# A change to a kernel

A Trainium2 kernel in raw Bass. Each change is traced through the code before it is run; then its result is given, and at the end why.

## The inputs

From the reference program:

~~~python
D_MODEL = 1024
BATCH = 1
SEQ = 256
DEPTH = 2
N_A = DEPTH // 2
N_B = DEPTH - N_A
LRU_WIDTH = D_MODEL
LRU_HEADS = 8
LRU_BLOCK = LRU_WIDTH // LRU_HEADS
LRU_CONV = 4
LRU_C = 8.0
N_HEADS = 8
HEAD_DIM = D_MODEL // N_HEADS
Q_BLOCK = 128
D_FF = 3 * D_MODEL
FFN_CONV = 3
DN_ALPHA = (2 * DEPTH) ** 0.25
DN_BETA = (8 * DEPTH) ** -0.25
LN_EPS = 1e-5
GRID_W = 64
CTX_LEN = 256
A_GROUPS = 4
A_GROUP_DIM = 128
A_WIDTH = A_GROUPS * A_GROUP_DIM
B_WIDTH = 512
CONV_WIDTH = 31
CONV_PAD = (CONV_WIDTH - 1) // 2
AB_IN = A_WIDTH + 2 * B_WIDTH
AB_MIX = A_WIDTH + B_WIDTH
C_HEADS = 4
C_KV_HEADS = 2
C_GROUP = C_HEADS // C_KV_HEADS
C_HEAD_DIM = 128
C_WIDTH = C_HEADS * C_HEAD_DIM
C_KV_WIDTH = C_KV_HEADS * C_HEAD_DIM
D_HEADS = 4
D_NOPE = 128
D_ROPE = 64
D_V = 128
Q_LORA = 384
KV_LORA = 256
D_WIDTH = D_HEADS * D_V
CD_IN = C_WIDTH + 2 * C_KV_WIDTH + Q_LORA + KV_LORA + D_ROPE
CD_MIX = C_WIDTH + D_WIDTH
ROPE_THETA = 10000.0
N_GROUPS = 4
EXPERTS_PER_GROUP = 8
TOP_K = 2
def setup_inputs(seed=0):
    out = dict(first_inputs(seed))
    for name, value in second_inputs(seed + 1).items():
        if name != "x":
            out[name + "_2"] = value
    return out
def setup_inputs(seed=0):
    import zlib
    import numpy as np
    out = dict(_drawn_inputs(seed))
    spreads = {}
    factors = {'lru_b_in': 3.617,
     'lru_conv_b': 4.266,
     'lru_b_gates': 8.0,
     'lru_b_out': 6.014,
     'ffn_conv_b': 6.565,
     'ctx_2': 3.014,
     'norm_mix_g_2': 3.889,
     'conv_b_2': 7.22,
     'conv_norm_g_2': 5.1,
     'q_norm_g_2': 8.0,
     'k_norm_g_2': 8.0,
     'cq_norm_g_2': 8.0,
     'ckv_norm_g_2': 8.0,
     'router_grp_b_2': 8.0,
     'router_exp_b_2': 5.64}
    for name, (base, spread) in spreads.items():
        noise = np.random.default_rng([zlib.crc32(name.encode()), seed]).standard_normal(out[name].shape)
        drawn = base * np.exp(spread * noise) if base else spread * noise
        out[name] = __import__('jax').numpy.asarray(drawn.astype(out[name].dtype))
    for name, factor in factors.items():
        out[name] = (out[name] * factor).astype(out[name].dtype)
    return out
~~~

## The kernel

This version passes the check below. Parts that the changes do not touch are left out, as marked.

~~~python
from contextlib import ExitStack
import numpy as np
import concourse.bass as bass
from concourse import mybir
ALU = mybir.AluOpType
ACT = mybir.ActivationFunctionType
AX = mybir.AxisListType
F32 = mybir.dt.float32
BF16 = mybir.dt.bfloat16
I32 = mybir.dt.int32
ds = bass.ds
P = 128
D = 1024
KT = D // P
S = 256
N2 = 2 * S
NH = 8
FF = 3 * D
CH = 512
# ... lines 20 to 22 left out
MSLOTS = 6
MOD_SLOT = 7
PAIRS = 7
# ... lines 26 to 29 left out
B = 64
NTOK = [2 * S, S]
NBLK = [2 * (((2 * n + NE * B) // B + 1) // 2) for n in NTOK]
# ... lines 33 to 67 left out
    for turn in range(NE // 2):
# ... lines 69 to 88 left out
    both = lambda a: a.reshape(2, P, S).transpose(1, 0, 2).reshape(P, 2 * S)
    put("cos_l", both(np.cos(ang)))
    put("sin_l", both(-np.sin(ang)))
    row, col = (l // GRID_W).astype(np.float32), (l % GRID_W).astype(np.float32)
# ... lines 93 to 121 left out
class Chain:
    def __init__(self, eng, sem):
        self.eng, self.sem, self.n, self.turn, self.per, self.start = eng, sem, 0, None, 0, 0
# ... lines 125 to 128 left out
    def wait(self, n):
# ... lines 130 to 136 left out
        self.turn, self.per, self.start = turn, per, self.n
    def end_loop(self, turns=None):
        assert self.n - self.start == self.per, (self.n - self.start, self.per)
        self.turn = None
        if turns is not None:
            self.n = self.start + self.per * turns
def build(nc, a):
    ctx = ExitStack()
    with ctx:
        def sb(name, shape, dt=F32):
            return ctx.enter_context(nc.sbuf_tensor(name, shape, dt))
        def sem(name):
            return ctx.enter_context(nc.semaphore(name))
# ... lines 150 to 152 left out
        X = sb("X", [P, KT, N2])
        H, S3 = (ring[:, MSLOTS + j, :].rearrange("p (k n) -> p k n", k=KT) for j in range(2))
        S1 = sb("S1", [P, KT, N2])
        S2 = sb("S2", [P, KT, N2])
# ... lines 157 to 159 left out
        modv = sb("modv", [P, 2, 48, 2])
        gsv = sb("gsv", [P, 4, KT, 2])
        cs = sb("cs", [P, 16])
        rw = sb("rw", [P, 2, KT, 36])
        rb = sb("rb", [1, 2, 36])
# ... lines 165 to 171 left out
        T = ctx.enter_context(nc.psum_tensor("T", [P, 8, 512], F32))
        def tabv(name, n, off=0, rows=P):
            return tab[0:rows, TAB[name] + off:TAB[name] + off + n]
        def vc(name, i=0, n=1):
            return vec[:, VEC[name] + i:VEC[name] + i + n]
        ident, ones = tabv("ident", P), tabv("ones", P)
        def flat(t):
            return t[:, :, :].rearrange("p a n -> p (a n)")
        def part(t, off, *dims):
            n = int(np.prod(dims))
            v = flat(t)[:, off:off + n]
            if len(dims) == 2:
                return v.rearrange("p (a b) -> p a b", a=dims[0])
            if len(dims) == 3:
                return v.rearrange("p (a b c) -> p a b c", a=dims[0], b=dims[1])
            return v
# ... lines 188 to 192 left out
        chunks, c0 = [], {}
# ... lines 194 to 222 left out
        def slot(c, k=KT, n=CH):
            return ring[:, slot_of[c], 0:k * n].rearrange("p (k n) -> p k n", k=k)
        def mslot(s, k=KT, n=CH):
            return ring[:, s, 0:k * n].rearrange("p (k n) -> p k n", k=k)
        w_landed = sems("w_landed", SLOTS)
        full, free = sems("bank_full", 4), sems("bank_free", 4)
# ... lines 229 to 235 stand in the diff
                        ("lgT1", 1), ("logit1", 1), ("rows1", 4), ("rank1", 2), ("comb1", 4)]:
            u0[name] = n_units
            n_units += n
        def bank(u, n=2 * S):
            return T[:, u % 4, 0:n]
        def pair(u):
            return T[:, u % 4, :].rearrange("p (a n) -> p a n", a=2)
        def take(pe, u):
            if u >= 4:
                pe.wait_ge(free[u % 4], u // 4)
        def got(eng, u):
            eng.wait_ge(full[u % 4], u // 4 + 1)
        def read(eng, u):
            eng.wait_ge(free[u % 4], u // 4 + 1)
# ... lines 250 to 255 left out
        last_unit = {}
        last_unit.update({
            c0["lru_in"] + j: (u0["lru_x"] + 2 * j + 1 if j < 2 else u0["lru_y1"] + 2 * j - 4) for j in range(4)})
        last_unit.update({c0["gates"]: u0["gates"] + 7})
        last_unit.update({c0["lru_out"] + j: u0["lru_out"] + 2 * j + 1 for j in range(2)})
# ... lines 261 to 267 stand in the diff
        last_unit.update({c0["out_cd"] + j: u0["out_cd"] + 2 * j + 1 for j in range(2)})
        s_const, s_tab, s_late, s_zero = sem("s_const"), sem("s_tab"), sem("s_late"), sem("s_zero")
        s_first = sems("s_first", 4)
        s_cs = sem("s_cs")
        s_sp = sem("s_sp")
        xbr_ready, a_ready = sem("xbr_ready"), sem("a_ready")
        m2_ready, mult_ready, hy_ready = sem("m2_ready"), sem("mult_ready"), sem("hy_ready")
        ln_src, ln_mean, ln_xc, ln_sq, ln_var = sem("ln_src"), sem("ln_mean"), sem("ln_xc"), sem("ln_sq"), sem("ln_var")
        ln_std, ln_nrm, x_ready = sem("ln_std"), sem("ln_nrm"), sem("x_ready")
        f_full, f_id, f_conv, f_gelu = sem("f_full"), sem("f_id"), sem("f_conv"), sem("f_gelu")
        g_ready, g_used = sem("g_ready"), sem("g_used")
        mod_acc_ready, mod_sum, mod_out = sem("mod_acc_ready"), sem("mod_sum"), sem("mod_out")
        f_gate, mod_red = sem("f_gate"), sem("mod_red")
# ... lines 281 to 287 stand in the diff
        act_own, dve_own = sem("act_own"), sem("dve_own")
        s_out = sem("s_out")
        r = {k: sem(k) for k in (
# ... lines 291 to 294 left out
        r["landed"] = {m: sem(f"landed{m}") for m in range(2, MSLOTS)}
        cd_sq, cd_qk, cd_n, cd_rot = sem("cd_sq"), sem("cd_qk"), sem("cd_n"), sem("cd_rot")
        so_a, so_m, so_e, so_n = sem("so_a"), sem("so_m"), sem("so_e"), sem("so_n")
        so_b, so_t, so_c, so_o = sem("so_b"), sem("so_t"), sem("so_c"), sem("so_o")
        spare_landed = sem("spare_landed")
        sc_done = (32 * PAIRS, 16 * (N_MIX + 1), 16 * (N_WIDE + 1))
        LATE, LATE_N = max(NBLK) + 2, max(NBLK) // 2 - 2 * PAIRS
        early_read, early_came = sem("early_read"), sems("early_came", 5)
        part_landed = sems("part_landed", 2)
        block = ctx.enter_context(nc.Block())
        N_CONST, N_LATE = 1, 5
        def head(n):
            return (n // 2, n % 2) if n < 8 else (4 + 2 * ((n - 8) // 4) + n % 2, (n - 8) // 2 % 2)
        def score(n):
            return T[:, 4 + n % 4, :]
        def soft_scale(n):
            return float(P) ** -0.5 if n < 8 else 192.0 ** -0.5
        def first_turn(eng, l):
            return 1 + eng.value_load(plan[0:1, 0, 0:1], min_val=NE // 2 - 1, max_val=NBLK[0] // 2 - 1) if l else 0
# ... lines 314 to 328 left out
        zw_at = [v[:, h, 0:CAUSAL] for v, n in ((part(H, 0, 4, 512), 4), (part(S3, 3072, 2, 512), 2),
                                                (part(S1, 0, 2, 512), 2)) for h in range(n)]
        Hx, Hc = part(H, 0, 8, S), part(H, 2048, 8, S)
        rs_ctx = std[:, 0, S:N2]
# ... lines 333 to 339 stand in the diff
        gwT, y_last = part(S1, 0, 512), part(S1, 3072, D)
        g0, g1 = part(H, 0, 4, D), part(S3, 0, 4, D)
        qk, vC, cq = part(S1, 0, 4, 512), part(S1, 2048, 4, 256), part(S1, 3072, 3, S)
# ... lines 343 to 350 left out
        def spare(c):
            if c == 0:
                return X[:, :, S:N2]
# ... lines 354 to 360 stand in the diff
            def released(c):
                for l in range(2):
                    t, j = divmod(c - c0[f"ffn{l}"], 5)
# ... lines 364 to 372 left out
                sp_.wait_ge(full[u % 4], u // 4 + 1)
            def static(c):
# ... lines 375 to 378 left out
                sp_.dma_start(slot(c, k, n), src).then_inc(w_landed[slot_of[c]], 16)
            def ffn(l):
# ... lines 381 to 385 left out
                def load(i, p, j):
# ... lines 387 to 390 left out
                    sp_.dma_start(slot(c, src.shape[1], src.shape[2]), src).then_inc(w_landed[slot_of[c]], 16)
# ... lines 392 to 417 left out
            def moe(l):
# ... lines 419 to 423 left out
                def load(m, w, at=None, sem_=None):
# ... lines 425 to 430 left out
                for m in (3, 4, 5, 2, 0, 1):
                    if l == 0 and m == 0:
                        u = u0["dft2"] + 3
                        sp_.wait_ge(full[u % 4], u // 4 + 1)
# ... lines 435 to 442 left out
                    load(m, weights[m % 3][l][m // 3:m // 3 + 1], sem_=even[m] if m < 2 else None)
                t0 = first_turn(sp_, l)
                if l == 1:
                    sp_.wait_ge(so_a, 16)
                    load_parts(0, 2, 3, part_home[1], part_landed[1])
                for j, u in ((1, (u0["out_ab"] + 7, None)[l]), (0, u0[f"rows{l}"] + 2 * TT[l] - 1)):
                    if u is None:
                        sp_.wait_ge(so_c, 16)
                    else:
                        sp_.wait_ge(full[u % 4], u // 4 + 1)
                    load(j, weights[j][l][2:3], MSLOTS + j, odd[j])
                def expert_of(i, s):
                    at = turn_of_layer(i, t0, l)
# ... lines 456 to 460 left out
                def gate_up_at(e, at, sems_):
                    for j in range(2):
                        load(j, weights[j][l][ds(e, 1)], at + j, sems_[j])
# ... lines 464 to 469 left out
                def refill_in_parts(n, e, at, sems_, read_all):
# ... lines 471 to 479 left out
                def turn(i, at, sems_, first_down=0, parts=(False, False), refill=True, ahead=None, nth_part=None):
                    if refill:
                        gate_up_at(expert_of(i + 1, 0), at, sems_)
                    a0, b0 = expert_of(i, 0), expert_of(i, 1)
                    if nth_part is not None:
                        refill_in_parts(nth_part, b0, 3, (r["landed"][3], r["landed"][4]), 2 * i + 2)
                    else:
                        gate_up(i, b0)
                    if parts[0]:
                        down_rest(i, 0, a0)
                    elif first_down is not None:
                        down(i, 0, a0 if first_down == 0 else expert_of(i + 1, 0))
                    if ahead is not None:
                        refill_in_parts(ahead, expert_of(i + 2, 0), *((MSLOTS, odd) if ahead == 2 else (0, even)), 2 * i + 3)
                    if parts[1]:
                        down_rest(i, 1, b0)
                    else:
                        down(i, 1, b0)
# ... lines 498 to 536 left out
            sp_.dma_start(slot(0)[:, :, half:CH], chunks[0][:, :, half:CH]).then_inc(w_landed[0], 16)
# ... lines 538 to 542 left out
            ffn(1)
            for c in range(c0["in_ab"], c0["in_cd"]): static(c)
            moe(0)
            for c in range(c0["in_cd"], len(chunks)): static(c)
            moe(1)
            for j in range(2):
                sp_.wait_ge(n_nrm, 8 * 4 + 4 * j + 4)
                sp_.dma_start(a["out"].rearrange("(k p) n -> p k n", p=P)[:, 4 * j:4 * j + 4, :],
                              H[:, 4 * j:4 * j + 4, 0:S]).then_inc(s_out, 16)
            sp_.wait_ge(s_out, 32)
        @block.tensor
        def _(pe):
            def landed(c):
                pe.wait_ge(w_landed[slot_of[c]], 16 * nth[c])
            def dense(c, n_tiles, rhs, u, width, k_tiles=KT, n=CH, m0=0, ready=None, each=None):
                w = slot(c, k_tiles, n)
                per = 512 // width
                for m in range(n_tiles):
                    if m % per == 0:
                        take(pe, u + m // per)
                    for k in range(k_tiles):
                        if m == 0 and ready is not None:
                            pe.wait_ge(ready[0], ready[1] + k + 1)
                        if m == 0 and each is not None:
                            each(k)
                        ins = pe.matmul(bank(u + m // per)[:, (m % per) * width:(m % per + 1) * width],
                                        w[:, k, (m0 + m) * P:(m0 + m + 1) * P], rhs(k),
                                        start=(k == 0), stop=(k == k_tiles - 1))
                    if m % per == per - 1 or m == n_tiles - 1:
                        ins.then_inc(full[(u + m // per) % 4], 1)
# ... lines 573 to 582 left out
            def keep_busy(n, bank_=5):
                for _ in range(n):
                    pe.matmul(T[:, bank_, :], zb[:, 0:P], zb[:, :], start=True, stop=True)
# ... lines 586 to 606 left out
            def layer_norm(i):
# ... lines 608 to 614 left out
                if i % 2 == 0:
                    for b in range(4):
                        ins = pe.matmul(T[:, 4 + b, :], zb[:, 0:P], zb[:, :], start=True, stop=False,
                                        skip_group_check=True)
# ... lines 619 to 670 left out
            def norm_sums(r, k_tiles=KT, n=N2, sq=S1, off=0):
                for k in range(k_tiles):
                    if k % 2 == 0:
                        pe.wait_ge(n_sq, nsq0[r] + k // 2 + 1)
                    ins = quarter_sums(sq[:, off + k, 0:n], n, k == 0, k == k_tiles - 1)
                ins.then_inc(n_ms, 1)
            def norm_spread(r, n=N2):
                pe.wait_ge(n_rs, r + 1)
                spread(n).then_inc(n_bc, 1)
            def norm(r, k_tiles=KT, n=N2, sq=S1, off=0):
                norm_sums(r, k_tiles, n, sq, off)
# ... lines 682 to 710 stand in the diff
                u = u0[f"rank{l}"]
                take(pe, u)
                pe.matmul(bank(u)[:, 0:tt * NE], tabv("before", P), rt[:, 0:tt * NE], start=True, stop=False,
                          skip_group_check=True)
# ... lines 715 to 717 left out
                ins.then_inc(full[u % 4], 1)
# ... lines 719 to 724 left out
                ins.then_inc(full[u % 4], 1)
# ... lines 726 to 738 left out
            def experts(l):
# ... lines 740 to 798 left out
                def down(i, s, elsewhere=False, home=0, last=True):
# ... lines 800 to 809 left out
                    for f in range(MJ):
                        off = (f % 2) * P + (f // 2) * B
                        for n in range(2):
                            out = T[n * B:(n + 1) * B, 4 + s, :]
                            w = (part_home[l] if f < home else wd)[:, f, n * 512:(n + 1) * 512]
                            if elsewhere:
                                at = 4 * (f % 2) + 2 * n
                                out, w = out.rearrange("p (a n) -> p a n", a=2), spare(f // 2)[:, at:at + 2, :]
# ... lines 818 to 826 stand in the diff
                up(t0, 0, 0, even, 1, in_parts=True)
                pe.wait_ge(r["planned"], l + 1)
                ql = final_turn(pe, l, 0)
                tl = t0 + ql
                in_front = (2 * PAIRS + 1) * l
                def turn(i, at, sems_, nth_, at1, sems1, nth1, elsewhere=False, homes=(0, 0), late=False, first=False,
                         down_early=False, came=(None, None), next_in_parts=False):
                    turn_hidden(i, 0)
                    if first:
                        up(i, 1, at1, sems1, nth1, in_parts=True)
                    turn_tokens(i + 1)
                    if not first:
                        up(i, 1, at1, sems1, nth1, in_parts=not late, came=came[0])
                    down(i, 0, elsewhere, homes[0])
                    turn_hidden(i, 1)
                    if down_early:
                        down(i, 1, home=homes[1])
                    if not late:
                        up(i + 1, 0, at, sems_, nth_, in_parts=next_in_parts, came=came[1])
                    if not down_early:
                        down(i, 1, home=homes[1])
                    if late:
                        up(i + 1, 0, at, sems_, nth_)
                def mixed_turn(i, at, sems_, nth_, nth1, wide=True, wide_next=True, came=None):
# ... lines 851 to 955 left out
            for j in range(2):
                landed(5 + j)
                dense(5 + j, 4, lambda k: kt8(hy, k), u0["lru_out"] + 2 * j, S,
                      ready=(hy_ready, 0) if j == 0 else None)
# ... lines 960 to 964 left out
            for what, h in att_order:
                u = att_u[what, h]
                if what in "kq":
                    if h % 2 == 0:
                        landed(c + "kq".index(what) + h)
                    dense(c + "kq".index(what) + h // 2 * 2, 2, lambda k: x1[:, k, :], u, S, m0=h % 2 * 2,
                          ready=(x_ready, 8) if (what, h) == ("k", 0) else None)
# ... lines 972 to 992 left out
                elif what == "b":
# ... lines 994 to 996 left out
                    ins = pe.matmul(bank(u)[:, S:CAUSAL], tabv("suffix", P), ll[:, S:CAUSAL], start=True, stop=True,
                                    skip_group_check=True)
                else:
                    ww = zw_at[h]
                    pe.matmul(bank(u, S), vv[:, 0, h * P:(h + 1) * P], ww[:, 0:S], start=True, stop=False,
                              skip_group_check=True)
# ... lines 1003 to 1049 left out
            for g in range(4):
# ... lines 1051 to 1053 left out
                for st in range(2):
# ... lines 1055 to 1059 left out
                    ins.then_inc(full[u % 4], 1)
            for g in range(4):
# ... lines 1062 to 1069 left out
                                        tabv("sin_l", S, t * S), start=False, stop=(t == 1))
                ins.then_inc(full[u % 4], 1)
            c, u = c0["out_ab"], u0["out_ab"]
# ... lines 1073 to 1106 stand in the diff
                if t % 2 == 0:
                    take(pe, u + 4 + t // 2)
                for k in range(KT):
                    ins = pe.matmul(pair(u + 4 + t // 2)[:, t % 2, :], H[:, k, t * P:(t + 1) * P],
                                    slot(c + 1)[:, k, 256:512], start=(k == 0), stop=(k == KT - 1))
                if t % 2 == 1:
                    ins.then_inc(full[(u + 4 + t // 2) % 4], 1)
            u = u0["ss_qk"]
            pe.wait_ge(cd_sq, 1)
            for j in range(4):
                take(pe, u + j)
                pe.matmul(bank(u + j), ones, cdsq[:, j, :], start=True, stop=True).then_inc(full[(u + j) % 4], 1)
# ... lines 1119 to 1124 left out
            for j in range(3):
# ... lines 1126 to 1128 left out
                pe.matmul(out, tabv("swap", P), rhs, start=True, stop=True).then_inc(full[(u + j) % 4], 1)
# ... lines 1130 to 1137 left out
            ins.then_inc(full[(u + 1) % 4], 1)
# ... lines 1139 to 1206 left out
            for t in range(4):
# ... lines 1208 to 1213 left out
                ins.then_inc(full[(u + t) % 4], 1)
# ... lines 1215 to 1244 left out
            weighted(15)
            pe.wait_ge(so_o, 16)
            for j in range(2):
# ... lines 1248 to 1258 stand in the diff
            A = nc.scalar.activation
            def ln_squares(i):
                nc.scalar.preload_act_table(ACT.Sqrt)
# ... lines 1262 to 1267 left out
            def ln_bias(i):
                for k in range(KT):
                    act.wait_ge(ln_nrm, 8 * i + k + 1)
                    A(x1[:, k, :], lns[:, k, :], ACT_F, bias=vc("ln_b", 8 * i + k)).then_inc(x_ready, 1)
# ... lines 1272 to 1290 left out
            def norm_squares(r, src, k_tiles=KT, n=N2, sq=S1, off=0, wait=None):
                for j in range(k_tiles // 2):
                    if wait is not None:
                        wait(2 * j + 1)
                    A(sq[:, off + 2 * j:off + 2 * j + 2, 0:n], src[:, 2 * j:2 * j + 2, 0:n],
                      ACT.Square).then_inc(n_sq, 1)
# ... lines 1297 to 1307 stand in the diff
            def norm(r, src, k_tiles=KT, n=N2, sq=S1, off=0, wait=None, shift=None, table=None):
                nc.scalar.preload_act_table(ACT.Sqrt)
                norm_squares(r, src, k_tiles, n, sq, off, wait)
                norm_root(r, k_tiles, n)
                if table is not None:
                    nc.scalar.preload_act_table(table)
                if shift is not None:
                    norm_shift(shift, n)
            def evac(u, out, n=512, rows=P, in_=None, scale=1.0, func=ACT_F, bias=0.0):
                got(act, u)
                A(out, bank(u, n)[0:rows, :] if in_ is None else in_, func, scale=scale, bias=bias)\
                    .then_inc(free[u % 4], 1)
# ... lines 1320 to 1327 stand in the diff
                act.wait_ge(r["ge"], l + 1)
                A(rt[:, 992:992 + 5 * tt], rt[:, 992:992 + 5 * tt], ACT.Exp).then_inc(r["gx"], 1)
            def experts(l):
# ... lines 1331 to 1376 left out
                def store(q, s):
# ... lines 1378 to 1384 left out
                    at = nc.s_assert_within(q, 2 * PAIRS, NBLK[l] // 2 - 1, skip_runtime_bounds_check_because=
# ... lines 1386 to 1395 left out
                def turn(q):
                    gate(t0 + q, 1)
                    hand_over(q, 0)
                    gate_next(q, False)
                    hand_over(q, 1)
# ... lines 1401 to 1519 left out
            act.wait_ge(u_zero, 1)
# ... lines 1521 to 1533 left out
            for m in range(4):
                got(act, ua + 4 + m)
                A(S1[:, 4 + m, 0:S], pair(ua + 4 + m)[:, 0, :], ACT.Sigmoid).then_inc(x_gate, 1)
# ... lines 1537 to 1544 left out
            for g in range(4):
                evac(u0["dft2"] + g, S1[:, g, :])
            norm(1, S3, 4, sq=S1, off=4, wait=lambda k: act.wait_ge(yc_ready, k + 1), table=ACT.Silu)
# ... lines 1548 to 1557 stand in the diff
            for j in range(2):
                evac(u + 2 + j, qk[:, 2 + j, :])
            read(act, u + 3)
            A(flat(S3)[:, 0:2048], flat(S1)[:, 0:2048], ACT.Square).then_inc(cd_sq, 1)
# ... lines 1562 to 1570 left out
            A(part(S3, 2048, 768), part(S1, 3072, 768), ACT.Square).then_inc(cd_sq, 1)
# ... lines 1572 to 1575 left out
            A(part(S3, 3072, 1024), part(S2, 0, 1024), ACT.Square).then_inc(cd_sq, 1)
# ... lines 1577 to 1598 left out
            for n in range(16):
                if n + 2 < 16:
                    powers(n + 2)
# ... lines 1602 to 1611 stand in the diff
            V = nc.vector
            STT = V.scalar_tensor_tensor
            def layer_norm(i):
# ... lines 1615 to 1625 left out
            def residual(units, i):
                for j, u in enumerate(units):
# ... lines 1628 to 1632 left out
                    ins.then_inc(free[u % 4], 1)
            def ffn(l):
# ... lines 1635 to 1677 left out
                def turn(i, p, nv, following):
# ... lines 1679 to 1760 left out
            def norm_rs(r, n=N2):
                dve.wait_ge(n_std, r + 1)
                V.reciprocal(std[:, 1, 0:n // 4], std[:, 0, 0:n // 4]).then_inc(n_rs, 1)
# ... lines 1764 to 1775 stand in the diff
                    src = bank(u)[:, v * S:(v + 1) * S] if half_ is None else pair(u)[:, half_, :]
                    ins = STT(out=X[:, k, v * S:(v + 1) * S], in0=src, scalar=modv[:, l, which * 8 + k, v:v + 1],
                              in1=X[:, k, v * S:(v + 1) * S], op0=ALU.mult, op1=ALU.add)
                return ins
            rel = rt[:, 720:728]
            def rows(l, turn, n):
                step = 4 // TT[l]
                for t in range(TT[l]):
# ... lines 1784 to 1786 left out
                    dve.wait_ge(r["oh_own"], (0 if turn is None else turn * 5) + (n + step * (t + 1)))
# ... lines 1788 to 1796 left out
            def route(l):
# ... lines 1798 to 1807 left out
                cnt, nb, ends, st = (rt[:, 752 + 32 * j:784 + 32 * j] for j in range(4))
                bc = lambda x, w: x.to_broadcast([P, tt, w])
                iota = lambda w: tab[:, TAB["iota"]:TAB["iota"] + w].unsqueeze(1).to_broadcast([P, tt, w])
                u = u0[f"logit{l}"]
                got(dve, u)
                lgp = bank(u, tt * 36).rearrange("p (t e) -> p t e", t=tt)
                G, E = lgp[:, :, 0:4], lg[:, :, 4:36]
                own(V.tensor_reduce(gm, G, AX.X, ALU.max))
                own(V.tensor_tensor(t4, G, bc(gm, 4), ALU.is_equal))
                own(STT(out=t4, in0=t4, scalar=-100.0, in1=iota(4), op0=ALU.mult, op1=ALU.add))
                own(V.tensor_reduce(gi_, t4, AX.X, ALU.min))
# ... lines 1819 to 1822 left out
                V.tensor_tensor(ge, G, bc(gm, 4), ALU.subtract).then_inc(free[u % 4], 1)
# ... lines 1824 to 1841 left out
                V.tensor_tensor(onehot[:, 0:tt, :].rearrange("p t (e j) -> p t e j", e=2),
                                tab[:, TAB["iota"] + 1:TAB["iota"] + 1 + B].unsqueeze(1).unsqueeze(1)
                                .to_broadcast([P, tt, 2, B]),
                                slot1.unsqueeze(3).to_broadcast([P, tt, 2, B]), ALU.is_equal).then_inc(r["oh"], 1)
# ... lines 1846 to 1851 left out
                V.tensor_copy(cnt, bank(u + 1, NE)).then_inc(free[(u + 1) % 4], 1)
                own.wait(n1)
                own.wait(n2)
                own(V.tensor_scalar(less, krow, kcol, None, ALU.is_lt))
                V.tensor_reduce(rcol, less, AX.X, ALU.add).then_inc(r["ranked"], 1)
                dve.wait_ge(r["ranked"], l + 1)
                V.tensor_scalar(eq, tabv("order", NE, 0, NE), rcol, None, ALU.is_equal)
                V.tensor_copy(rt[:, 544:544 + n], bank(u, n)).then_inc(free[u % 4], 1)
# ... lines 1860 to 1876 left out
                nx = nb_ - NE
                cmp_ = flat(S1)[0:1, 2048:2048 + nx * NE].rearrange("p (b e) -> p b e", b=nx)
                io = tab[0:1, TAB["iota"]:TAB["iota"] + nb_]
                fl = rt[0:1, 880:880 + nb_ + 1]
                for j in range(1, 3):
                    read(dve, u0[f"rows{l}"] + 2 * tt - j)
                n1 = own.mark(V.tensor_tensor(st, ends, nb, ALU.subtract))
                own(V.tensor_tensor(cmp_, ends[0:1, :].unsqueeze(1).to_broadcast([1, nx, NE]),
                                    io[:, 0:nx].unsqueeze(2).to_broadcast([1, nx, NE]), ALU.is_le))
                own(V.tensor_reduce(fl[:, NE + 1:nb_ + 1].unsqueeze(2), cmp_, AX.X, ALU.add))
                own.mark(V.tensor_scalar(fl[:, NE + 1:nb_ + 1], fl[:, NE + 1:nb_ + 1], float(NE - 1), None, ALU.min))
# ... lines 1888 to 1899 left out
                own.wait(n1)
            def places_of_tokens(l):
# ... lines 1902 to 1916 left out
                own.wait(n1)
                own.mark(V.tensor_reduce(gm, oh1, AX.X, ALU.add))
                own.wait(n2)
# ... lines 1920 to 1944 left out
            def experts(l):
# ... lines 1946 to 1957 left out
                def rows_in_y():
# ... lines 1959 to 1963 left out
                    for k in range(2):
                        at, kept, moved = rt[:, 688 + 4 * k:688 + 4 * k + tt], rt[:, 980:980 + tt], rt[:, 984:984 + tt]
# ... lines 1966 to 2114 left out
            def scales(l):
                for q in range(2 * l, 2 * l + 2):
                    w = q % 2
                    gain = vc(("norm_mix_g", "norm_ffn_g")[w], 8 * l, 8).unsqueeze(2).to_broadcast([P, 8, 2])
# ... lines 2119 to 2169 left out
            def taps(m, t, v0, v1):
# ... lines 2171 to 2174 left out
                else:
                    own.wait(last[m, v0])
# ... lines 2177 to 2205 left out
            dve.wait_ge(n_std, 2)
            V.reciprocal(std[:, 1, 0:P], std[:, 0, 0:P]).then_inc(n_rs, 1)
            dve.wait_ge(n_bc, 2)
# ... lines 2209 to 2223 stand in the diff
                    op0=ALU.mult, op1=ALU.mult))
            STT(out=part(S1, 1024, 1024), in0=part(S1, 1024, 1024), scalar=vc("k_g"), in1=part(S3, 1024, 1024),
# ... lines 2226 to 2228 left out
            for j in range(3):
# ... lines 2230 to 2235 left out
                ins.then_inc(free[(u + j) % 4], 1)
# ... lines 2237 to 2249 left out
            def scaled(j, out):
                u = u0["uq"] + j
                got(dve, u)
                V.tensor_tensor(out.rearrange("p (a n) -> p a n", a=2), pair(u),
                                std[:, 0:1, 0:S].to_broadcast([P, 2, S]), ALU.mult).then_inc(free[u % 4], 1)
# ... lines 2255 to 2271 left out
            V.tensor_tensor(t2, bank(u + 2, S), sin, ALU.mult).then_inc(free[(u + 2) % 4], 1)
            own(V.tensor_copy(kr[:, S:N2], bank(u + 1)[:, S:N2]))
            V.tensor_tensor(kr[:, 0:S], bank(u + 1, S), cos, ALU.mult).then_inc(free[(u + 1) % 4], 1)
# ... lines 2275 to 2305 left out
            for j in range(4):
                u = u0["out_cd"] + j
                got(dve, u)
# ... lines 2309 to 2319 stand in the diff
            for dst_, src in (
                (X[:, :, S:N2], a["ctxT"].rearrange("(k p) n -> p k n", p=P)),
                (rw[:, 0], a["router_w"][0].rearrange("(k p) n -> p k n", p=P)),
# ... lines 2323 to 2327 left out
            pool.memset(flat(S2)[:, 0:4 * 2 * (S + 2 * PADC)], 0.0).then_inc(u_zero, 1)
# ... lines 2329 to 2335 left out
            pool.dma_start(y_rows[NO_ROW:NO_ROW + P].rearrange("p (a n) -> p a n", n=CH // 2),
                           zv.unsqueeze(1).to_broadcast([P, 4, CH // 2])).then_inc(r["zeroed"], 16)
# ... lines 2338 to 2373 left out
def kernel(**inputs):
# ... lines 2375 to 2379 left out
    def tiles(v):
# ... lines 2381 to 2406 left out
~~~

## The check

Each version is built for the chip and then run in the instruction-level simulator with its race detector on. The run must end, and the outputs must be finite and agree with the reference within bounds. A version can fail by a data race, a semaphore race, a deadlock, NaN or inf, wrong values, a read of memory that it has not written, or a refusal by the build. The simulator fills memory that was never written with NaN and refuses most reads of bytes that still belong to an earlier tile. The race detector takes semaphore waits and drains, with what follows from them, as order. Queue order serves between TensorE's matmuls and transposes, except in the row-tile case below; on another engine it does not order a compute instruction's write after an earlier compute instruction's read, whatever the distance. It also counts as data races, when nothing orders them, two engines on one PSUM bank and 32-partition quadrant, reads included; two matmuls from different row tiles of one tiling mode into one bank and quadrant; and two Pool instructions in which different Q7 cores both read or both write the same 16 partitions, the cores being counted from each operand's start partition. A wait on an engine's compute instruction covers its earlier compute instructions. Most reads of SBUF or PSUM bytes last written under another tensor's name are refused, padding included.

## Change 1, to the kernel above

~~~diff
--- before.py
+++ after.py
@@ -229,7 +229,7 @@
         u0, n_units = {}, 0
         for name, n in [("lru_x", 4), ("lru_y0", 1), ("gates", 8), ("lru_y1", 3), ("lru_out", 4),
                         ("att", 12 + 3 * NH), ("attn_out", 4), ("in_ab", 12), ("dft1", 8), ("dft2", 4), ("out_ab", 8),
-                        ("lgT0", 1), ("logit0", 1), ("rows0", 8), ("rank0", 2), ("comb0", 8),
+                        ("rows_ctx", 4), ("lgT0", 1), ("logit0", 1), ("rows0", 4), ("rank0", 2), ("comb0", 8),
                         ("in_cd", 6), ("ss_qk", 4), ("in_cd2", 3), ("rope_c", 3), ("in_cd3", 2), ("ss", 2), ("uq", 3),
                         ("ukv_k", 4), ("rope_d", 3), ("ukv_v", 4),
                         ("out_cd", 4),
@@ -261,7 +261,7 @@
         last_unit.update({c0["kqv"] + j: att_u["kqkqvv"[j], (1, 1, 3, 3, 1, 3)[j]] for j in range(6)})
         last_unit.update({c0["attn_out"] + j: u0["attn_out"] + 2 * j + 1 for j in range(2)})
         last_unit.update({c0["in_ab"] + j: u0["in_ab"] + (7, 7, 11)[j] for j in range(3)})
-        last_unit.update({c0["out_ab"] + j: u0["out_ab"] + 4 * j + 3 for j in range(2)})
+        last_unit.update({c0["out_ab"] + j: u0["out_ab"] + 2 * j + 5 for j in range(2)})
         last_unit.update({c0["in_cd"] + j: (u0["in_cd"] + 1, u0["in_cd"] + 5, u0["in_cd2"] + 2, u0["in_cd3"] + 1)[j]
                           for j in range(4)})
         last_unit.update({c0["uq"]: u0["uq"] + 2, c0["ukv"]: u0["ukv_v"] + 3})
@@ -281,7 +281,7 @@
         at_ln, at_l, at_e, at_w0, at_w = sem("at_ln"), sem("at_l"), sem("at_e"), sem("at_w0"), sem("at_w")
         gs_ready = sem("gs_ready")
         c_sq, c_ms, c_std, c_nrm, c_ready = sem("c_sq"), sem("c_ms"), sem("c_std"), sem("c_nrm"), sem("c_ready")
-        u_zero, x_gate = sem("u_zero"), sem("x_gate")
+        u_zero, x_gate, lg_ctx = sem("u_zero"), sem("x_gate"), sem("lg_ctx")
         n_sq, n_ms, n_std, n_nrm, h_ready = sem("n_sq"), sem("n_ms"), sem("n_std"), sem("n_nrm"), sem("h_ready")
         ln_rs, ln_bc, n_rs, n_bc = sem("ln_rs"), sem("ln_bc"), sem("n_rs"), sem("n_bc")
         yc_ready, yn_ready, yb_ready = sem("yc_ready"), sem("yn_ready"), sem("yb_ready")
@@ -333,7 +333,8 @@
         U = part(S2, 0, 4, 2, S + 2 * PADC)
         fa = part(H, 0, 4, 4, 256)
         hrow = part(S2, 0, 4, D)
-        lgT = part(S1, 0, 512)[0:36, :]
+        lgT, lgT_ctx = part(S1, 0, S)[0:36, :], part(S1, 0, S)[B:B + 36, :]
+        row_sq = part(S1, 2048, 8, S)
         yb = part(S1, 3072, 2, 512)
         xgT, sg, hm, hT = part(S1, 0, 8, P), part(S1, 1024, 2, 256), part(S1, 1536, 2, 256), part(S1, 2048, 2, 256)
         onehot = part(S1, 2560, 4, P)
@@ -354,7 +355,7 @@
             return tab[:, TAB["dft_d"]:TAB["dft_d"] + 2 * D].rearrange("p (k n) -> p k n", n=S)
         part_home = (tabv("cos_l", D).rearrange("p (f n) -> p f n", f=1), part(S2, 2048, 2, D))
         TT = [NTOK[l] // P for l in range(2)]
-        nsq0 = [0, 4, 6, 10, 14, 18]
+        nsq0 = [0, 4, 6, 10, 14, 18, 22]
         ACT_F = ACT.Identity
         @block.sync
         def _(sp_):
@@ -682,29 +683,39 @@
                 keep_busy(6)
                 norm_spread(r, n)
                 keep_busy(6)
+            def rows_turned(u, j, v):
+                take(pe, u + j)
+                for k in range(4):
+                    t = 2 * v + j // 2
+                    ins = pe.transpose(bank(u + j)[:, k * P:(k + 1) * P],
+                                       H[:, 4 * (j % 2) + k, t * P:(t + 1) * P], ident)
+                ins.then_inc(full[(u + j) % 4], 1)
             def route(l):
                 tt = TT[l]
-                u, n = u0[f"lgT{l}"], tt * P
+                u = u0[f"lgT{l}"]
                 take(pe, u)
-                pe.matmul(bank(u, n)[0:36, :], rb[0:1, l, :], ones[0:1, 0:1].to_broadcast([1, n]), start=True, stop=False)
+                for v in range(tt // 2):
+                    pe.matmul(bank(u, S)[v * B:v * B + 36, :], rb[0:1, l, :], ones[0:1, 0:1].to_broadcast([1, S]),
+                              start=True, stop=False)
                 for k in range(KT):
-                    pe.wait_ge(h_ready, 16 * l + 8 + k + 1)
-                    ins = pe.matmul(bank(u, n)[0:36, :], rw[:, l, k, :], H[:, k, 0:n], start=False, stop=(k == KT - 1))
+                    pe.wait_ge(h_ready, 16 * (l + 1) + k + 1)
+                    for v in range(tt // 2):
+                        ins = pe.matmul(bank(u, S)[v * B:v * B + 36, :], rw[:, l, k, :], H[:, k, v * S:(v + 1) * S],
+                                        start=False, stop=(k == KT - 1))
                 ins.then_inc(full[u % 4], 1)
                 read(pe, u)
+                if l == 0:
+                    pe.wait_ge(lg_ctx, 1)
                 u = u0[f"logit{l}"]
                 take(pe, u)
                 for t in range(tt):
-                    ins = pe.transpose(bank(u)[:, t * 36:(t + 1) * 36], lgT[:, t * P:(t + 1) * P], ident[0:36, 0:36])
+                    at = t // 2 * B
+                    ins = pe.transpose(bank(u)[:, t * 36:(t + 1) * 36],
+                                       (lgT, lgT_ctx)[t // 2][:, (t % 2) * P:(t % 2 + 1) * P],
+                                       ident[at:at + 36, at:at + 36])
                 ins.then_inc(full[u % 4], 1)
-                for t in range(tt):
-                    for hf in range(2):
-                        u = u0[f"rows{l}"] + 2 * t + hf
-                        take(pe, u)
-                        for k in range(4):
-                            ins = pe.transpose(bank(u)[:, k * P:(k + 1) * P],
-                                               H[:, 4 * hf + k, t * P:(t + 1) * P], ident)
-                        ins.then_inc(full[u % 4], 1)
+                for j in range(4):
+                    rows_turned(u0[f"rows{l}"], j, 0)
                 keep_busy(8)
                 pe.wait_ge(r["m_ready"], l + 1)
                 m_ = rt[:, 0:tt * NE].rearrange("p (t e) -> p t e", t=tt)
@@ -818,9 +829,8 @@
                             ins = pe.matmul(out, hT[:, s, off:off + B], w, start=(f == 0), stop=(f == MJ - 1))
                     if last:
                         ins.then_inc(r["y_full"], 1)
-                for j in range(1, 5):
-                    if 2 * TT[l] >= j:
-                        read(pe, u0[f"rows{l}"] + 2 * TT[l] - j)
+                for j in range(4):
+                    read(pe, u0[f"rows{l}"] + j)
                 even, odd, second = r["a_even"][2 * l:2 * l + 2], r["a_odd"][2 * l:2 * l + 2], (r["landed"][3], r["landed"][4])
                 turn_tokens(t0, k_sort=(3, 6)[l])
                 sort_tables(l)
@@ -1073,34 +1083,52 @@
             landed(c)
             landed(c + 1)
             read(pe, u0["dft2"] + 3)
-            def out_ab(m, tiles):
-                for k in tiles:
-                    if k >= 4:
-                        pe.wait_ge(yb_ready, k - 3)
-                    rhs = S1[:, k, :] if k < 4 else S3[:, k - 4, :]
-                    ins = pe.matmul(bank(u + m), slot(c + m // 4)[:, k, (m % 4) * P:(m % 4 + 1) * P], rhs,
-                                    start=(k == 0), stop=(k == KT - 1))
+            def out_ab(j, v, tiles, alone):
+                for i in range(2):
+                    m = 2 * j + i
+                    for k in tiles:
+                        if k >= 4:
+                            pe.wait_ge(yb_ready, k - 3)
+                        rhs = (S1[:, k, :] if k < 4 else S3[:, k - 4, :])[:, v * S:(v + 1) * S]
+                        ins = pe.matmul(pair(u + 4 * (1 - v) + j)[:, i, :], slot(c + m // 4)[:, k, (m % 4) * P:(m % 4 + 1) * P],
+                                        rhs, start=(k == 0 and (alone or i == 0)), stop=(k == KT - 1),
+                                        skip_group_check=not alone)
                 return ins
-            for m in range(4):
-                take(pe, u + m)
-                out_ab(m, range(4))
-                if m == 1:
+            def out_of(j, v, tiles, alone):
+                out_ab(j, v, tiles, alone).then_inc(full[(u + 4 * (1 - v) + j) % 4], 1)
+            for j in range(4):
+                take(pe, u + j)
+                out_ab(j, 1, range(4), False)
+                if j == 1:
                     norm_sums(1, 4, sq=S1, off=4)
-                if m == 2:
+                if j == 2:
                     norm_spread(1)
-            for m in range(4):
-                out_ab(m, range(4, 8)).then_inc(full[(u + m) % 4], 1)
-            for m in range(4, 8):
-                take(pe, u + m)
-                out_ab(m, range(8)).then_inc(full[(u + m) % 4], 1)
-            norm(2, sq=S2)
+            for j in range(4):
+                out_of(j, 1, range(4, 8), False)
+            for j in range(4):
+                take(pe, u + 4 + j)
+                out_of(j, 0, range(8), True)
+                if j == 0:
+                    norm_sums(2, n=S, sq=row_sq)
+                if j == 1:
+                    norm_spread(2, n=S)
+            turn = lambda j: rows_turned(u0["rows_ctx"], j, 1)
+            pe.wait_ge(h_ready, 16)
+            turn(0)
+            turn(1)
+            norm_sums(3, n=S, sq=row_sq)
+            turn(2)
+            keep_busy(3)
+            norm_spread(3, n=S)
+            turn(3)
+            keep_busy(3)
             route(0)
             experts(0)
             combine(0)
-            norm(3, sq=S2)
+            norm(4, sq=S2)
             u, c = u0["in_cd"], c0["in_cd"]
             landed(c)
-            dense(c, 4, lambda k: H[:, k, 0:S], u, S, ready=(h_ready, 16))
+            dense(c, 4, lambda k: H[:, k, 0:S], u, S, ready=(h_ready, 24))
             landed(c + 1)
             dense(c + 1, 2, lambda k: H[:, k, :], u + 2, N2)
             for t in range(4):
@@ -1248,11 +1276,11 @@
                 c = c0["out_cd"] + j
                 landed(c)
                 dense(c, 4, lambda k: kt8(oo, k), u0["out_cd"] + 2 * j, S)
-            norm(4, n=S)
+            norm(5, n=S)
             route(1)
             experts(1)
             combine(1)
-            norm(5, n=S, sq=S2)
+            norm(6, n=S, sq=S2)
         @block.scalar
         def _(act):
             own = Chain(act, act_own)
@@ -1297,11 +1325,11 @@
             def norm_root(r, k_tiles=KT, n=N2):
                 act.wait_ge(n_ms, r + 1)
                 A(std[:, 0, 0:n // 4], T[:, 7, 0:n // 4], ACT.Sqrt, scale=1.0 / (k_tiles * P), bias=RMS_EPS).then_inc(n_std, 1)
-            def norm_shift(shift, n=N2, out=H):
+            def norm_shift(shift, n=N2, out=H, v0=0):
                 l, w, q = shift
                 for k in range(KT):
                     act.wait_ge(n_nrm, 8 * q + k + 1)
-                    for v in range(n // S):
+                    for v in range(v0, v0 + n // S):
                         ins = A(out[:, k, v * S:(v + 1) * S], out[:, k, v * S:(v + 1) * S], ACT_F,
                                 bias=modv[:, l, 24 * w + k, v:v + 1])
                     ins.then_inc(h_ready, 1)
@@ -1320,8 +1348,8 @@
             def route(l):
                 tt = TT[l]
                 u = u0[f"lgT{l}"]
-                evac(u, lgT[:, 0:tt * P], in_=bank(u, tt * P)[0:36, :])
-                for j in range(2 * tt):
+                evac(u, lgT, in_=bank(u, S)[0:36, :])
+                for j in range(4):
                     u = u0[f"rows{l}"] + j
                     evac(u, hrow[:, j // 2, :].rearrange("p (k q) -> p k q", k=KT)[:, :, (j % 2) * 64:(j % 2 + 1) * 64],
                          in_=bank(u).rearrange("p (q k) -> p k q", k=KT))
@@ -1548,10 +1576,15 @@
             for m in range(4):
                 act.wait_ge(yn_ready, m + 1)
                 A(S3[:, m, :], S3[:, m, :], ACT.Silu).then_inc(yb_ready, 1)
-            norm(2, X, sq=S2, wait=lambda k: read(act, u0["out_ab"] + k), shift=(0, 1, 1), table=ACT.Exp)
+            norm(2, X[:, :, S:N2], n=S, sq=row_sq, wait=lambda k: read(act, u0["out_ab"] + k // 2))
+            norm_shift((0, 1, 1), n=S, v0=1)
+            norm_squares(3, X, n=S, sq=row_sq, wait=lambda k: read(act, u0["out_ab"] + 4 + k // 2))
+            norm_root(3, n=S)
+            nc.scalar.preload_act_table(ACT.Exp)
+            norm_shift((0, 1, 2), n=S)
             route(0)
             experts(0)
-            norm(3, X, sq=S2, wait=lambda k: read(act, u0["comb0"] + 4 + k // 2), shift=(1, 0, 2))
+            norm(4, X, sq=S2, wait=lambda k: read(act, u0["comb0"] + 4 + k // 2), shift=(1, 0, 3))
             u = u0["in_cd"]
             for j in range(2):
                 evac(u + j, part(S1, 512 * j, 512))
@@ -1602,10 +1635,10 @@
                 if n >= 1:
                     heads_out(n - 1)
             heads_out(15)
-            norm(4, X, n=S, wait=lambda k: read(act, u0["out_cd"] + k // 2), shift=(1, 1, 3), table=ACT.Exp)
+            norm(5, X, n=S, wait=lambda k: read(act, u0["out_cd"] + k // 2), shift=(1, 1, 4), table=ACT.Exp)
             route(1)
             experts(1)
-            norm(5, X, n=S, sq=S2, wait=lambda k: read(act, u0["comb1"] + k // 2))
+            norm(6, X, n=S, sq=S2, wait=lambda k: read(act, u0["comb1"] + k // 2))
         @block.vector
         def _(dve):
             own = Chain(dve, dve_own)
@@ -1764,12 +1797,13 @@
             def norm(r, gain, n=N2, out=H):
                 norm_rs(r, n)
                 norm_scale(r, gain, n, out)
-            def norm_scale(r, gain, n=N2, out=H):
+            def norm_scale(r, gain, n=N2, out=H, v0=0):
                 dve.wait_ge(n_bc, r + 1)
                 for k in range(KT):
-                    for v in range(n // S):
+                    for j in range(n // S):
+                        v = v0 + j
                         ins = STT(out=out[:, k, v * S:(v + 1) * S], in0=X[:, k, v * S:(v + 1) * S],
-                                  scalar=gain(k, v), in1=T[:, 6, v * S:(v + 1) * S], op0=ALU.mult, op1=ALU.mult)
+                                  scalar=gain(k, v), in1=T[:, 6, j * S:(j + 1) * S], op0=ALU.mult, op1=ALU.mult)
                     ins.then_inc(n_nrm, 1)
             def add_gated(u, k, l, which, width, half_=None):
                 for v in range(width // S):
@@ -2209,15 +2243,41 @@
             for m in range(4):
                 STT(out=S3[:, m, :], in0=S3[:, m, :], scalar=vc("conv_norm_g", m), in1=T[:, 6, :],
                     op0=ALU.mult, op1=ALU.mult).then_inc(yn_ready, 1)
-            for k in range(KT):
-                u = u0["out_ab"] + k
+            def add_mixed(j, v):
+                u = u0["out_ab"] + 4 * (1 - v) + j
                 got(dve, u)
-                add_gated(u, k, 0, 2, N2).then_inc(free[u % 4], 1)
-            norm(2, lambda k, v: gsv[:, 1, k, v:v + 1])
+                for i in range(2):
+                    k = 2 * j + i
+                    ins = STT(out=X[:, k, v * S:(v + 1) * S], in0=pair(u)[:, i, :], scalar=modv[:, 0, 16 + k, v:v + 1],
+                              in1=X[:, k, v * S:(v + 1) * S], op0=ALU.mult, op1=ALU.add)
+                ins.then_inc(free[u % 4], 1)
+            def ctx_row(j):
+                u = u0["rows_ctx"] + j
+                got(dve, u)
+                V.tensor_copy(hrow[:, 2 + j // 2, :].rearrange("p (k q) -> p k q", k=KT)[:, :, (j % 2) * 64:(j % 2 + 1) * 64],
+                              bank(u).rearrange("p (q k) -> p k q", k=KT)).then_inc(free[u % 4], 1)
+            shifts = lambda k, v: gsv[:, 1, k, v:v + 1]
+            for j in range(4):
+                add_mixed(j, 1)
+            add_mixed(0, 0)
+            norm_rs(2, n=S)
+            add_mixed(1, 0)
+            norm_scale(2, shifts, n=S, v0=1)
+            add_mixed(2, 0)
+            add_mixed(3, 0)
+            ctx_row(0)
+            ctx_row(1)
+            norm_rs(3, n=S)
+            ctx_row(2)
+            norm_scale(3, shifts, n=S)
+            ctx_row(3)
+            u = u0["lgT0"]
+            got(dve, u)
+            V.tensor_copy(lgT_ctx, T[B:B + 36, u % 4, 0:S]).then_inc(lg_ctx, 1)
             route(0)
             experts(0)
             combine(0)
-            norm(3, lambda k, v: gsv[:, 2, k, v:v + 1])
+            norm(4, lambda k, v: gsv[:, 2, k, v:v + 1])
             read(dve, u0["ss_qk"] + 3)
             own(V.reciprocal(cdsq, cdsq))
             own(STT(out=part(S1, 0, 1024), in0=part(S1, 0, 1024), scalar=vc("q_g"), in1=part(S3, 0, 1024),
@@ -2309,11 +2369,11 @@
                 for h in range(2):
                     ins = add_gated(u, 2 * j + h, 1, 2, S, h)
                 ins.then_inc(free[u % 4], 1)
-            norm(4, lambda k, v: gsv[:, 3, k, v:v + 1], n=S)
+            norm(5, lambda k, v: gsv[:, 3, k, v:v + 1], n=S)
             route(1)
             experts(1)
             combine(1)
-            norm(5, lambda k, v: vc("final_g", k), n=S)
+            norm(6, lambda k, v: vc("final_g", k), n=S)
         @block.gpsimd
         def _(pool):
             pool.wait_ge(s_tab, 16)
~~~

### Trace

1. Hunks in order.
   - Unit table: `rows_ctx` 4 is added and `rows0` goes from 8 to 4.
   - `last_unit` of `out_ab` becomes `2*j+5`.
   - Semaphore `lg_ctx` is added.
   - Views `lgT`, `lgT_ctx` (S1, partitions 0:36 and 64:100) and `row_sq` (S1 2048..4095) are set.
   - `nsq0` gains 22.
   - PE `route`: two 36-row outputs in one bank, transposes from two partition bases, `rows_turned`. `experts` reads four row units.
   - PE `out_ab` is split by half v, and norms 2 and 3 run at n=S. Later norms are renumbered 4, 5, 6.
   - ACT gets `v0` in `norm_shift`, a new `route` evacuation, and renumbered norms with q 1, 2, 3, 4.
   - DVE gets `v0` in `norm_scale`, `add_mixed`, `ctx_row`, the `lgT_ctx` copy, and renumbered norms.

2. Units. The counts before `out_ab` are 4+1+8+3+4+36+4+12+8+4 = 84. So `out_ab` is 84..91, `rows_ctx` 92..95, `lgT0` 96, `logit0` 97, `rows0` 98..101, `rank0` 102..103, `comb0` 104. The sum 4+1+1+4+2+8 = 20 equals the old 1+1+8+2+8, so later banks do not move. PE issues them in that order. Chunk `out_ab`+0 holds m 0..3, last used at v=0, j=1, unit +5; chunk 1 ends at +7. `2*j+5` gives 5 and 7. Closed.

3. Accumulation in the v=1 halves. Both i share a bank, with start only at i=0, k=0. That clears the bank's bits, and i=1 at k=0 finds its own columns clear and overwrites. Tiles 4..7 then add. In the v=0 form each i runs all 8 tiles before the next start, so the second clear touches bits of a finished sum only. Closed.

4. Can PE and DVE block each other? PE at unit 88 takes bank 0 after `add_mixed(0, 1)`. `norm_spread(2)` at j=1 needs `norm_rs(2)`, which follows `add_mixed(0, 0)`, and that needs unit 88 full, already issued. `turn(0)` needs `h_ready` 16, hence `norm_scale(2)`, hence that spread. `norm_spread(3)` needs `norm_rs(3)` after `ctx_row(1)`, unit 93, turned before it. Unit 96 needs unit 92 freed by `ctx_row(0)`. No cycle among these waits.

5. Norm buffers. ACT rewrites `row_sq` for norm 3 after `norm_root(2)` waited for `n_ms` 3, which covers PE's reads. `std[:, 0]` is rewritten after ACT's `n_nrm` waits, which follow DVE's reciprocal. T bank 6 is rewritten after `n_rs` 4, raised behind `norm_scale(2)`. `n_sq` totals are 4, 6, 10, 14, 18, 22, matching `nsq0`. `h_ready`: ctx ends at 16, lanes at 24, in_cd at 32, layer 1 at 40. PE waits 17..24, 25..32 and 33..40. Closed.

6. `lgT0`, bank 0. ACT reads partitions 0:36 (quadrants 0, 1) while DVE reads 64:100 (quadrants 2, 3). Different quadrants do not collide. PE waits for both `read(pe, u)` and `lg_ctx` 1 before the transposes. The two S1 writes are to disjoint partitions. Closed.

7. `logit0`, unit 97, bank 1. The loop is `for t in range(tt)` with tt = 4. For t = 0 and 1 the operands are `lgT[:, ...]` with `ident[0:36, 0:36]`, SBUF partitions 0..35. For t = 2 and 3 they are `lgT_ctx` with `ident[64:100, 64:100]`, partitions 64..99. Is this one row tile? The contraction is 36 rows, more than 32, so the tile spans 64 rows. The Trainium skill's TensorE page says the row position follows where the operands start in SBUF, so t=1 is at row 0 and t=2 at row 64, in one tiling mode. The output of every t is `bank(u)[:, t * 36:(t + 1) * 36]`: all 128 partitions, same bank, all four quadrants. Columns 36..71 and 72..107 differ, yet the conflict is counted per bank and quadrant.

8. Does anything order t=1 before t=2? Between them stands no wait; the one increment is `ins.then_inc(full[u % 4], 1)` after the loop. Queue order does not serve across row tiles of one tiling mode. The skill's PSUM page says two TensorE writes from different row tiles of one tiling mode into one bank × quadrant raise the collision error. Before the change all four transposes started at partition 0. The bias and k matmuls of `lgT0` contract from partition 0 and write separate quadrants, so they are clear. The pair t=1, t=2 is a PSUM conflict on every schedule. This is a fault.

9. `n_nrm` elsewhere. DVE raises it 8 per `norm_scale`. With q = 0 for the first norm, norm 2 ends at 16, norm 3 at 24, norm 4 at 32, norm 5 at 40 and norm 6 at 48. ACT's q values 1, 2, 3, 4 agree. The final store on the sync engine still reads `sp_.wait_ge(n_nrm, 8 * 4 + 4 * j + 4)`, that is 36 and 40. Formerly the final norm raised 33..40. Now those values are reached in norm 5, before `route(1)`, and the final norm raises 41..48.

10. After `moe(1)`'s last load, the sync engine can therefore start the DMA from `H[:, 4 * j:4 * j + 4, 0:S]` with no wait on norm 6. DVE's `norm_scale(6)` writes the same H bytes, and no printed line makes it wait for `s_out`. So the DMA read and the DVE writes are unordered, and the stored output may hold earlier contents of H. This is a second data race, with wrong values behind it.

11. `ctx_row` writes S2 2048..4095. U occupies 4*2*(S+2*PADC) columns of S2 and its readers are in lines left out, so that ordering cannot be judged; it is not needed for the verdict.

12. Weighing. The row-tile conflict in `logit0` comes first, in layer 0's routing, and is certain. The stale `n_nrm` wait comes at the end and is also a race. Wrong values would follow only if the detector had passed both. The forecast is a data race, by the PSUM conflict first.

Verdict before the run: it fails with a data race (chance of passing: 3 in 100).

### Result

The version failed with a data race.

~~~text
PsumBankConflict: PSUM bank conflict (core 0): PE WRITE(T) and the earlier PE WRITE(T) both use PSUM bank 1, partitions 0-31, and nothing orders them: the earlier instruction is PE instruction #2437 and engine PE is only synchronized with PE instructions through #2435. PSUM collision: two Tensor Engine matmuls from different row tiles (stationary operands at SBUF partitions 0 and 64, tiling mode 64x128) write the same PSUM bank quadrant (partitions 0-127 and 0-127) without ordering. The PE array runs different row tiles of one tiling mode concurrently; on trn2 this is NRT error 1004 (PSUM_COLLISION) at 4 or more fp32 columns per matmul and silently wrong sums at 1-2 columns.
Prior Instruction I-3880 :  PE Matmult out=[dt.float32@T_set+548:[[4096, 128], [1, 36]]] in=[dt.float32@tab_set:[[3875, 36], [1, 36]], dt.float32@S1_set+128:[[4096, 36], [1, 128]]] start_tensor_calc=True stop_tensor_calc=True is_transpose=True tile_size=(64, 128) tile_position=(0, 0) 
Current Instruction I-3881 :  PE Matmult out=[dt.float32@T_set+584:[[4096, 128], [1, 36]]] in=[dt.float32@tab_set+248064:[[3875, 36], [1, 36]], dt.float32@S1_set+262144:[[4096, 36], [1, 128]]] start_tensor_calc=True stop_tensor_calc=True is_transpose=True tile_size=(64, 128) tile_position=(64, 0) 
~~~

## Trying a fix

Step 8 found this: I-3880 is t=1 at row tile 0, I-3881 t=2 at row tile 64, both writing bank 1 (unit 97). Step 10's stale `n_nrm` base becomes 40. Two `rows0` waits still name units 104 and 105, in `comb0`; they must name `rows0`'s last.

~~~diff
--- before.py
+++ after.py
@@ -447,5 +447,5 @@
                     sp_.wait_ge(so_a, 16)
                     load_parts(0, 2, 3, part_home[1], part_landed[1])
-                for j, u in ((1, (u0["out_ab"] + 7, None)[l]), (0, u0[f"rows{l}"] + 2 * TT[l] - 1)):
+                for j, u in ((1, (u0["out_ab"] + 7, None)[l]), (0, u0[f"rows{l}"] + 3)):
                     if u is None:
                         sp_.wait_ge(so_c, 16)
@@ -548,5 +548,5 @@
             moe(1)
             for j in range(2):
-                sp_.wait_ge(n_nrm, 8 * 4 + 4 * j + 4)
+                sp_.wait_ge(n_nrm, 8 * 5 + 4 * j + 4)
                 sp_.dma_start(a["out"].rearrange("(k p) n -> p k n", p=P)[:, 4 * j:4 * j + 4, :],
                               H[:, 4 * j:4 * j + 4, 0:S]).then_inc(s_out, 16)
@@ -710,4 +710,7 @@
                 take(pe, u)
                 for t in range(tt):
+                    if t == 2:
+                        ins.then_inc(lg_ctx, 1)
+                        pe.wait_ge(lg_ctx, 2)
                     at = t // 2 * B
                     ins = pe.transpose(bank(u)[:, t * 36:(t + 1) * 36],
@@ -1914,5 +1917,5 @@
                 fl = rt[0:1, 880:880 + nb_ + 1]
                 for j in range(1, 3):
-                    read(dve, u0[f"rows{l}"] + 2 * tt - j)
+                    read(dve, u0[f"rows{l}"] + 4 - j)
                 n1 = own.mark(V.tensor_tensor(st, ends, nb, ALU.subtract))
                 own(V.tensor_tensor(cmp_, ends[0:1, :].unsqueeze(1).to_broadcast([1, nx, NE]),
~~~

The t=1 transpose raises `lg_ctx` to 2, so t=2 starts after it completes; that increment follows the earlier wait for 1. The rows waits become units 100 and 101, all issued before the experts, and the store waits for 44 and 48. Layer 1 has no t=2. The remaining risk is a left-out wait with an old count, or the overlap of `U` and `hrow`; a pass is somewhat likelier than not. Chance of passing: 66 in 100.

The patched version passed the check.

The pass confirms that the patch cures the collision: the raise of `lg_ctx` to 2 orders t=1 before t=2. It gives up the overlap of those two transposes and nothing of the change. The `rows0` and `n_nrm` corrections passed together with it, so no run proves any of them alone. The patched version was not run on a chip. Units 100 and 101 both serve DVE's loop, so "they must name `rows0`'s last" fits only the sync engine's wait exactly.

## Why change 1 failed

The rule comes from the PSUM page of the Trainium skill: two TensorE writes from different row tiles of one tiling mode into one bank and quadrant can collide unless they are ordered, and queue order does not order them. Before the change every transpose into the logit bank read `lgT` and `ident[0:36, 0:36]` from partition 0, which is one row tile, so queue order was enough.

A wait on a bank's count must be met by something that does not itself depend on what the waiter issues after that wait. With `rows0` cut to four units, an index taken from `TT[l]` or `tt` runs past the group into `comb0` in layer 0; this is a separate fault, which the failing run did not report.

A chip would be harmed too: the skill page gives error 1004 at 4 or more fp32 columns, and these are 36 wide (not run).

The trace in hindsight. Steps 7 and 8 decided it, naming t=1 and t=2. Step 12 is false: "Wrong values would follow only if the detector had passed both". Past the first race the kernel would likely hang in layer 0, before it reached the final store of steps 9 and 10 (not run). Unit `rows0` is 98, so the sync engine's `2 * TT[l] - 1` names unit 105, which is `comb0`+1, likely filled only after the experts have used that load. DVE's `2 * tt - j` names 105 and 104. Step 2 recounted the units but never followed these readers. Steps 9 and 10 found the late fault, and the patched version's waits of 44 and 48 fit the final norm's 41..48. Step 11 rested on left-out lines; the patched version's pass shows no race there in the simulator.

To carry over. When a matmul or transpose operand moves to another start partition, check whether TensorE neighbours from a different row tile of the same tiling mode write the same PSUM bank and quadrant with nothing but queue order between them. When a unit group shrinks, recount every wait that indexes into it by the old size.
